# A change to a kernel

A Trainium2 kernel in raw Bass. Each change is traced through the code before it is run; then its result is given, and at the end why.

## The inputs

From the reference program:

~~~python
D_MODEL = 1024
BATCH = 1
SEQ = 256
DEPTH = 1
DEC_BATCH = 8
DEC_SEQ = 1
PAST_LEN = 1024
PAGE_SIZE = 128
GDN_HEADS = 8
GDN_DK = 128
GDN_DV = 128
CONV_WIDTH = 4
GDN_CHUNK = 64
GDN_QK_W = GDN_HEADS * GDN_DK
GDN_V_W = GDN_HEADS * GDN_DV
CONV_DIM = 2 * GDN_QK_W + GDN_V_W
MLA_HEADS = 8
Q_LORA = 512
KV_LORA = 512
QK_NOPE = 128
QK_ROPE = 64
V_HEAD = 128
MLA_V_W = MLA_HEADS * V_HEAD
ROPE_THETA = 10000.0
Q_BLOCK = 128
ATTN_SCALE = (QK_NOPE + QK_ROPE) ** -0.5
N_EXPERTS = 32
TOP_K = 4
D_EXPERT = 1024
SWIGLU_LIMIT = 7.0
SWIGLU_ALPHA = 1.702
EXPERT_BLOCK = 128
NORM_EPS = 1e-6
IN_SIZES = (CONV_DIM, GDN_V_W, GDN_HEADS, GDN_HEADS, Q_LORA, KV_LORA, QK_ROPE, D_MODEL, D_MODEL)
IN_COLS = CONV_DIM + GDN_V_W + 2 * GDN_HEADS + Q_LORA + KV_LORA + QK_ROPE + 2 * D_MODEL
kernel_name = 'hybrid_gdn_mla_moe_adaln_step'
~~~

The reference program's inputs, by name, type and shape:

~~~text
x_prompt: float32 [1, 256, 1024]
x_sample: float32 [8, 1, 1024]
c_prompt: float32 [1, 1024]
c_sample: float32 [8, 1024]
cache_kv: float32 [1, 80, 128, 512]
cache_pe: float32 [1, 80, 128, 64]
state_ssm: float32 [1, 8, 8, 128, 128]
state_conv: float32 [1, 8, 3, 3072]
page_table: int32 [8, 8]
norm_mix_w: float32 [1, 1024]
norm_ffn_w: float32 [1, 1024]
w_ada: float32 [1, 1024, 6144]
b_ada: float32 [1, 6144]
w_in: float32 [1, 1024, 7248]
conv_w: float32 [1, 3072, 4]
A_log: float32 [1, 8]
dt_bias: float32 [1, 8]
gdn_norm_w: float32 [1, 128]
w_o_gdn: float32 [1, 1024, 1024]
q_norm_w: float32 [1, 512]
kv_norm_w: float32 [1, 512]
w_uq: float32 [1, 512, 1536]
w_uk: float32 [1, 8, 512, 128]
w_uv: float32 [1, 8, 512, 128]
w_o_mla: float32 [1, 1024, 1024]
w_out: float32 [1, 1024, 1024]
w_router: float32 [1, 1024, 32]
b_router: float32 [1, 32]
w_gu: float32 [1, 32, 1024, 2048]
b_gu: float32 [1, 32, 2048]
w_dn: float32 [1, 32, 1024, 1024]
b_dn: float32 [1, 32, 1024]
w_ada_final: float32 [1024, 2048]
b_ada_final: float32 [2048]
norm_final_w: float32 [1024]
~~~

## The kernel

This version passes the check below. Parts that the changes do not touch are left out, as marked.

~~~python
from contextlib import ExitStack
import numpy as np
import concourse.bass as bass
from concourse import mybir
F32 = mybir.dt.float32
I32 = mybir.dt.int32
ALU = mybir.AluOpType
ACT = mybir.ActivationFunctionType
AX = mybir.AxisListType.X
AXY = mybir.AxisListType.XY
P = 128
D = 1024
KD = D // P
NPR = 256
NSA = 8
T = NPR + NSA
H = 8
CONVT = 3 * H
RING = 6
CH = 4096
PAGES = 8
NPHYS = 80
LORA = 4
ROPE = 64
SCALE = (128 + 64) ** -0.5
EPS = 1e-6
NEG = -1e30
NE = 32
SLOT = 64
NJ = 48
NJ1 = NJ + 1
LEVELS = 7
MOD_PRE = 10
MOD_GDN = 3
C_ID, C_ONE, C_U, C_STR, C_PERM = 0, 128, 256, 384, 512
C_LEV = 640
C_COS = C_LEV + LEVELS * P
C_SIN = C_COS + T
C_NEG = C_SIN + T
C_IOTA = C_NEG + 384
C_J = C_IOTA + SLOT
C_J64 = C_J + NJ1
C_E = C_J64 + NJ1
C_B8 = C_E + 1
C_EPS = C_B8 + 16
C_TWO = C_EPS + 1
C_OWN = C_TWO + P
C_COL = C_OWN + NSA
NCONST = C_COL + 4 * H - 1
S_NMIX, S_NFFN, S_NFIN = 0, 8, 16
S_NQ, S_NKV, S_NGDN = 24, 28, 32
S_BADA = 33
S_ALOG = S_BADA + 64
S_DT = S_ALOG + 8
S_BR = S_DT + 8
S_CW = S_BR + NE
S_WSM = S_CW + CONVT * 4
WSM = 16 + ROPE + 32
S_CT = S_WSM + KD * WSM
NSMALL = S_CT + KD * 32
ADA, QKV, ADA2, SSM, ZZ, CQ, CKV, UQN, UQR, UV, UK, UKT = 0, 4, 10, 22, 24, 26, 27, 28, 29, 30, 31, 32
KV_AT = (UKT + 1, UKT + 7, UKT + 13, UKT + 19)
OG, GA, GB = KV_AT[0] + 4, KV_AT[1] + 4, KV_AT[2] + 4
UV2 = KV_AT[3] + 4
OM, WO = UV2 + 1, UV2 + 3
NCH = WO + 2
assert NCH % RING == 0
def ada_chunk(i):
    return ADA + i if i < 4 else ADA2 + i - 4
def kv_chunk(b, what):
    return KV_AT[2 * (b // 4) + what] + b % 4
KV_OF = {kv_chunk(b, what): (b, what) for b in range(NSA) for what in range(2)}
def build_program(nc, t):
    ctx = ExitStack()
    with ctx:
        def sb(name, shape, dt=F32):
            return ctx.enter_context(nc.sbuf_tensor(name, shape, dt))
        def sem(name):
            return ctx.enter_context(nc.semaphore(name))
# ... lines 80 to 88 left out
        regC = sb("regC", [P, 10240])
        pages_sb = sb("pages_sb", [1, NSA * PAGES], I32)
        banks = ctx.enter_context(nc.psum_tensor("banks", [P, 8, 512], F32))
# ... lines 92 to 95 left out
        before = con[:, C_STR:C_STR + P]
# ... lines 97 to 102 left out
        convw = small[:, S_CW:S_CW + CONVT * 4].rearrange("p (m j) -> p m j", j=4)
        qkvT = regA[:, :].rearrange("p (m t) -> p m t", t=T)
        oG = regB
        def cut(reg, at, *shape):
            n = 1
            for s in shape:
                n *= s
            v = reg[:, at:at + n]
            if len(shape) == 2:
                v = v.rearrange("p (a b) -> p a b", b=shape[1])
            if len(shape) == 3:
                v = v.rearrange("p (a b c) -> p a b c", b=shape[1], c=shape[2])
            return v
# ... lines 116 to 129 left out
        AT = cut(regC, 0, 2, G4)
# ... lines 131 to 135 left out
        VB = cut(regC, 6144, 2, G4)
        KBG = cut(regC, 7168, 2, G4)
# ... lines 138 to 208 left out
        mrs2 = cut(regC, 6200, T)
        x32 = cut(regC, 0, CONVT, 32)
        krow = cut(regC, 4724, 4, 2, P)
        ksr = cut(regC, 1024, 2, P)
        vnr = cut(regC, 1280, 2, P)
# ... lines 214 to 221 left out
        slot_in = [sem(f"slot_in{i}") for i in range(RING)]
        dve_line = sem("dve_line")
        act_line = sem("act_line")
        root_ready = sem("root_ready")
        sq_ready = sem("sq_ready")
        ss_ready = sem("ss_ready")
        mod_ready = sem("mod_ready")
        mod_evac = sem("mod_evac")
        mod_row = sem("mod_row")
        mod_turned = sem("mod_turned")
        h_ready = sem("h_ready")
        proj_ready = sem("proj_ready")
        proj_evac = sem("proj_evac")
        ab_ready = sem("ab_ready")
        conv_done = sem("conv_done")
        sig_done = sem("sig_done")
        silu_done = sem("silu_done")
        l2sq = sem("l2sq")
        l2ss = sem("l2ss")
        l2done = sem("l2done")
        ab_act = sem("ab_act")
        bg_done = sem("bg_done")
        tr_ready = sem("tr_ready")
        tr_evac = sem("tr_evac")
        stored = sem("stored")
        names = {}
        def stage(name):
            if name not in names:
                names[name] = sem(name)
            return names[name]
        once_steps = {
            "pe_steps": ("ab_made", "cum_ready", "oss_turned", "kpe_ready", "kpe_turned", "qlat_ready", "ltok_ready", "os_ready", "os_turned", "logits_T", "logits"),
            "act_steps": ("x32_ready", "krow_copied", "kpe_copied", "qns_ready", "osr_copied", "os_copied"),
            "dve_steps": ("upad_zero", "cum_read", "kpe_rot", "logits_copied", "v8_ready", "e1h_ready", "m1_ready", "items_ready"),
            "pool_steps": ("x32_zero", "att_zero"),
        }
        def once(name):
            for line, steps in once_steps.items():
                if name in steps:
                    return stage(line), steps.index(name) + 1
        block = ctx.enter_context(nc.Block())
        used = {}
        for i in range(16):
            used[ada_chunk(i)] = (mod_ready, i + 1)
        for i in range(6):
            used[QKV + i] = (proj_ready, 4 * (i + 1))
        for i in range(2):
            used[SSM + i] = (stage(f"ssm_stored{i}"), 16)
        for i in range(2):
            used[ZZ + i] = (stage("z_ready"), 4 * (i + 1))
        used[CQ] = (stage("lat_ready"), 4)
        used[CKV] = (stage("lat_ready"), 8)
        used[UQN] = (stage("q_ready"), 8)
        used[UQR] = (stage("q_ready"), 12)
        used[UK] = (stage("kn_ready"), 8)
        used[UV] = (stage("vt_ready"), 4)
        used[UKT] = once("qlat_ready")
        for b in range(NSA):
            used[kv_chunk(b, 0)] = (stage("st_ready"), b // 4 + 1)
            used[kv_chunk(b, 1)] = (stage("ol_ready"), b // 4 + 1)
        used[UV2] = once("os_ready")
        for i in range(2):
            used[OG + i] = (stage("out_ready"), 4 * (i + 1))
            used[GA + i] = (stage("out_ready"), 8 + 4 * (i + 1))
            used[GB + i] = (stage("out_ready"), 16 + 4 * (i + 1))
            used[OM + i] = (stage("out_ready"), 24 + 4 * (i + 1))
            used[WO + i] = (stage("out_ready"), 32 + 4 * (i + 1))
        arrive = {}
        count = [0] * RING
# ... lines 291 to 294 left out
        def weights(pe, n):
            pe.wait_ge(slot_in[n % RING], arrive[n])
            return ring[n % RING][:, :].rearrange("p (k c) -> p k c", c=512)
        pe_mm = nc.tensor.matmul
        def doubling(c, lv, g):
            return (c * (LEVELS - 1) + lv - 1) * 2 + g + 1
        def chunk_k(n, m, k):
            return ring[n % RING][:, k * 512 + m * P:k * 512 + (m + 1) * P]
# ... lines 303 to 325 left out
        HALF = D // 2
        both = con[0:2, C_TWO:C_TWO + P]
        def number_of_items(eng):
            eng.wait_ge(*once("items_ready"))
            return eng.value_load(items[0:1, 0:1], min_val=1, max_val=NJ)
        def for_items(eng, K, first, item):
            with eng.Fori(first, NE) as j:
                with eng.If(j < K):
                    item(j)
            with eng.If(K > NE):
                with eng.Fori(NE, NJ) as j:
                    with eng.If(j < K):
                        item(j)
        def moe_loads(sp):
            def load(c, e):
                if c < 4:
                    src = wgu[bass.ds(e, 1), :, CH * c:CH * (c + 1)].rearrange("a p n -> p (a n)")
                    sp.dma_start(ring[c][:, :], src).then_inc(slot_in[c], 16)
                else:
                    src = wdn[bass.ds(e, 1), :, 4 * (c - 4):4 * (c - 3), :].rearrange("a p m n -> p (a m) n")
                    sp.dma_start(ring[c][:, :].rearrange("p (m n) -> p m n", m=4), src).then_inc(slot_in[c], 16)
            def load_bias(e):
                sp.dma_start(brow[0:2, :], t["biases"][bass.ds(e, 1), :, :].rearrange("a h n -> h (a n)")).then_inc(brow_in, 16)
# ... lines 349 to 351 left out
            K = number_of_items(sp)
            load_bias(0)
            def item(j):
                e = sp.value_load(items[0:1, bass.ds(j + 1, 1)], min_val=0, max_val=NE - 1)
                for c in range(RING):
                    sp.wait_ge(moe_read, j * 6 + (c - 5))
                    load(c, e)
                load_bias(e)
            for_items(sp, K, 1, item)
        def moe_tensor(pe):
            K = number_of_items(pe)
            def gather(n):
                pe.wait_ge(sel_new, n)
                for i, r in tok_tiles:
                    for y in range(2):
                        mm = pe_mm(bank[2][SLOT * y:SLOT * (y + 1), :], lhsT=self_[0:r, i, :],
                                   rhs=h2tok[0:r, i, 4 * y:4 * y + 4, :].rearrange("p k c -> p (k c)"),
                                   start=(i == 0), stop=(i == 2), skip_group_check=True)
                mm.then_inc(gathered, 1)
            def turn_gathered(n):
                pe.wait_ge(gtok_copied, n)
                for q in range(4):
                    mm = pe_mm(bank[3][:, P * q:P * (q + 1)], lhsT=gtok[:, P * q:P * (q + 1)], rhs=ident, start=True, stop=True)
                mm.then_inc(g_turned, 1)
            def scatter(j):
                pe.wait_ge(ytok_copied, j + 1)
                pe.wait_ge(selT_copied, j + 1)
                for q in range(4):
                    b = (6, 2)[q % 2]
                    if q >= 2:
                        pe.wait_ge(acc_added, j * 4 + q)
                    for y in range(2):
                        r = slice(SLOT * y, SLOT * (y + 1))
                        mm = pe_mm(bank[b + y][:, 0:T], lhsT=ytok[r, P * q:P * (q + 1)], rhs=selT[r, :], start=True, stop=True)
                    mm.then_inc(scattered, 1)
# ... lines 387 to 439 left out
        def moe_scalar(act):
            A = nc.scalar.activation
            K = number_of_items(act)
# ... lines 443 to 463 left out
        LINKS = 2
        def moe_vector(dve, link):
            V = nc.vector
            K = number_of_items(dve)
# ... lines 468 to 471 left out
            def choose(col):
                for i, r in tok_tiles:
                    ins = V.tensor_scalar(self_[0:r, i, :], iota[0:r, :], rr[0:r, i, col], None, ALU.is_equal)
                return ins
            def add(j):
                for q in range(4):
                    b = (6, 2)[q % 2]
                    dve.wait_ge(scattered, j * 4 + (q + 1))
                    pair = acc[:, q::4, :]
                    V.tensor_tensor(pair, pair, banks[:, b:b + 2, 0:T], ALU.add).then_inc(acc_added, 1)
# ... lines 482 to 484 left out
                def after(ins):
                    n[0] += 1
                    ins.then_inc(moe_line, 1)
                    dve.wait_ge(moe_line, j * LINKS + n[0])
# ... lines 489 to 515 left out
            def read_pages(samples):
                for b in samples:
                    phys[b] = [sp.value_load(pages_sb[0:1, b * PAGES + i:b * PAGES + i + 1], min_val=0, max_val=NPHYS - 1) for i in range(PAGES)]
            def load_rotary(b):
                if b >= 4:
                    sp.wait_ge(stage("pe_used"), b - 3)
                for i in range(PAGES):
                    sp.dma_start(peT[b % 4][:, P * i:P * i + P], t["peT"][bass.ds(phys[b][i], 1), :, :].rearrange("a p c -> p (a c)")
                                 ).then_inc(stage(f"pe_in{b % 4}"), 16)
# ... lines 525 to 560 left out
        def _(pe):
# ... lines 562 to 566 left out
            def square_sum(b, k, before):
                pe.wait_ge(sq_ready, before + k + 1)
                return pe_mm(bank[b][:, 0:T], lhsT=ones, rhs=msq2[:, k, :], start=(k == 0), stop=(k == KD - 1))
            def modulate(i, b):
                n = ada_chunk(i)
                weights(pe, n)
                for k in range(KD):
                    for q in range(4):
                        mm = pe_mm(bank[b][32 * q:32 * q + 32, 0:P], lhsT=cT[:, k, :], rhs=chunk_k(n, q, k),
                                   start=(k == 0), stop=(k == KD - 1))
                mm.then_inc(mod_ready, 1)
            def turn_mod(i, b, at=0):
                pe.wait_ge(mod_row, i + 1)
                pe_mm(bank[b][:, at:at + P], lhsT=mrow[:, i % 2, :], rhs=ident, start=True, stop=True).then_inc(mod_turned, 1)
# ... lines 581 to 589 left out
            def row_sum(i, rows=2 * H):
                return con[:, C_COL + 2 * H - 1 - i:C_COL + 2 * H - 1 - i + rows]
            def small_projection(out, weights_of, r):
                for k in range(KD):
                    pe.wait_ge(stage("modulated"), r * KD + k + 1)
                    pe_mm(out[:, 0:NPR], lhsT=weights_of(k), rhs=hT[:, k, 0:NPR], start=(k == 0), stop=(k == KD - 1), skip_group_check=True)
                pe.wait_ge(h_ready, r + 1)
                for k in range(KD):
                    mm = pe_mm(out[:, NPR:T], lhsT=weights_of(k), rhs=hT[:, k, NPR:T], start=(k == 0), stop=(k == KD - 1), skip_group_check=True)
                return mm
# ... lines 600 to 647 left out
            for c in range(2):
                tok = slice(c * P, (c + 1) * P)
                def products(g):
# ... lines 651 to 660 left out
                    for i in range(4):
                        h = 4 * g + i
                        pe_mm(bank[b0 + 2][:, i * P:(i + 1) * P], lhsT=qkvT[:, H + h, tok], rhs=qkvT[:, H + h, tok], start=True, stop=True)
                    for i in range(4):
                        h = 4 * g + i
                        mm = pe_mm(bank[b0 + 3][:, i * P:(i + 1) * P], lhsT=qkvT[:, H + h, tok], rhs=qkvT[:, h, tok], start=True, stop=True)
                    mm.then_inc(stage("gd_prod"), 1)
                if c == 1:
                    pe.wait_ge(stage("gd_out"), 2)
                products(0)
                for g in range(2):
                    for w in range(2):
                        for i in range(4):
                            mm = pe_mm(bank[2 * w + g][:, i * P:(i + 1) * P],
                                       lhsT=qkvT[:, H * (1 + w) + 4 * g + i, tok], rhs=ident,
                                       start=True, stop=True)
                        mm.then_inc(tr_ready, 1)
# ... lines 678 to 681 left out
                for i in range(MOD_GDN + 1):
# ... lines 683 to 686 left out
                    if i >= 1:
                        turn_mod(first + i - 1, 6 + (i - 1) % 2, P * ((i - 1) // 2))
                for lv in range(LEVELS):
                    for g in range(2):
                        q = (c * LEVELS + lv) * 2 + g + 1
                        pe.wait_ge(stage("lt_done"), q)
                        if lv == 0:
                            pe.wait_ge(stage("prep_done"), 2 * c + 2)
# ... lines 695 to 698 left out
                    for g in range(2 if lv else 0):
                        pe.wait_ge(stage("lx_copied"), doubling(c, lv, g))
                        for i in range(4 if lv < LEVELS - 1 else 0):
                            s = slice(i * P, (i + 1) * P)
                            pe_mm(bank[2 + g][:, s], lhsT=XTm[:, g, s], rhs=LTm[:, g, s], start=True, stop=True)
                        for i in range(4):
                            s = slice(i * P, (i + 1) * P)
                            mm = pe_mm(bank[4 + g][:, s], lhsT=LTm[:, g, s], rhs=XTm[:, g, s], start=True, stop=True)
                        mm.then_inc(stage("xlx_done"), 1)
                for g in range(2):
                    pe.wait_ge(stage("x_done"), (c + 1) * 2 * LEVELS if g == 1 else (c + 1) * 2 * LEVELS - 1)
                    for i in range(4):
                        s = slice(i * P, (i + 1) * P)
                        mm = pe_mm(bank[g][:, s], lhsT=XTm[:, g, s], rhs=VB[:, g, s], start=True, stop=True)
                    if c == 1:
                        for i in range(4):
                            s = slice(i * P, (i + 1) * P)
                            mm = pe_mm(bank[2 + g][:, s], lhsT=KBG[:, g, s], rhs=XTm[:, g, s], start=True, stop=True)
                    mm.then_inc(stage("uw_done"), 1)
                if c == 1:
                    for g in range(2):
                        pe.wait_ge(stage("wt_copied"), g + 1)
                        for i in range(4):
                            s = slice(i * P, (i + 1) * P)
                            mm = pe_mm(bank[4 + g][:, s], lhsT=Xm[:, g, s], rhs=Sst[:, g, s], start=True, stop=True)
                        mm.then_inc(stage("ws_done"), 1)
                pe.wait_ge(mod_evac, MOD_PRE + MOD_GDN * (c + 1))
                for g in range(2):
                    pe.wait_ge(stage("vn_done"), 2 * c + g + 1)
                    for i in range(4):
                        s = slice(i * P, (i + 1) * P)
                        mm = pe_mm(bank[6 + g][:, s], lhsT=VB[:, g, s], rhs=Aqk[:, g, s], start=True, stop=(c == 0))
                        if c == 1:
                            mm = pe_mm(bank[6 + g][:, s], lhsT=Sst[:, g, s], rhs=qg[:, g, s], start=False, stop=True)
                    for i in range(4):
                        s = slice(i * P, (i + 1) * P)
                        mm = pe_mm(bank[2 + g][:, s], lhsT=K2[:, g, s], rhs=VB[:, g, s], start=True, stop=True)
                    mm.then_inc(stage("os_done"), 1)
            pe.wait_ge(stage("gd_out"), 4)
            pe.wait_ge(*once("x32_ready"))
            def state_product(w, g, base):
                for y in range(2):
                    for j in range(4):
                        mm = pe_mm(bank[base + y][32 * j:32 * j + 32, :], lhsT=x32[:, w * H + 4 * g + j, :],
                                   rhs=ssm_view[g][:, j, 4 * y:4 * y + 4, :].rearrange("p b v -> p (b v)"), start=True, stop=True)
                return mm
            for g in range(2):
                pe.wait_ge(stage("decayed"), g + 1)
                state_product(1, g, 2 * g).then_inc(stage("sample_products"), 1)
            for w in range(2):
                for g in range(2):
                    for j in range(4):
                        mm = pe_mm(bank[4 + w][32 * j:32 * j + 32, P * g:P * (g + 1)], lhsT=x32[:, (2 - w) * H + 4 * g + j, :],
                                   rhs=ident, start=True, stop=True)
            for j in range(4):
                mm = pe_mm(bank[6][32 * j:32 * j + 32, 0:2], lhsT=ident[0:NSA, 0:32], rhs=beta_tok[0:NSA, 2, j::4], start=True, stop=True)
            mm.then_inc(stage("sample_products"), 1)
            pe.wait_ge(*once("krow_copied"))
            for g in range(2):
                for y in range(2):
                    u = 2 * g + y
                    if u < 2:
                        pe.wait_ge(stage("vnm_ready"), u + 1)
                    else:
                        pe.wait_ge(stage("snew"), u - 1)
                    for j in range(4):
                        mm = pe_mm(bank[4 * y + j][:, :], lhsT=krow[:, j, g, :], rhs=vnm[:, g, 512 * y:512 * y + 512], start=True, stop=True)
                    mm.then_inc(stage("outer"), 1)
            pe.wait_ge(stage("snew"), 4)
            for g in range(2):
                mm = state_product(0, g, 2 * g)
                mm.then_inc(stage("oss_ready"), 1)
            for g in range(2):
                pe.wait_ge(stage("oss_row"), g + 1)
                mm = pe_mm(bank[4][:, P * g:P * (g + 1)], lhsT=ksr[:, g, :], rhs=ident, start=True, stop=True)
            mm.then_inc(once("oss_turned")[0], 1)
            def project_z(m):
                weights(pe, ZZ + m // 4)
                if m >= 4:
                    pe.wait_ge(stage("z_evac"), m - 3)
                for k in range(KD):
                    mm = pe_mm(bank[m % 4][:, 0:T], lhsT=chunk_k(ZZ + m // 4, m % 4, k), rhs=hT[:, k, :], start=(k == 0), stop=(k == KD - 1))
                mm.then_inc(stage("z_ready"), 1)
# ... lines 782 to 818 left out
            for m in range(12):
# ... lines 820 to 823 left out
                W = 1024 if m < 8 else 512
# ... lines 825 to 845 left out
            def keys(h):
                pe.wait_ge(stage("kn_evac"), h - 1) if h >= 2 else pe.wait_ge(stage("q_evac"), 12)
                for k in range(LORA):
                    mm = pe_mm(bank[6 + h % 2][:, 0:NPR], lhsT=wk[:, k, h, :], rhs=latT[:, k, 0:NPR], start=(k == 0), stop=(k == LORA - 1))
                mm.then_inc(stage("kn_ready"), 1)
# ... lines 851 to 1041 left out
        def _(act):
            line = [0]
            def link(ins):
                line[0] += 1
                ins.then_inc(act_line, 1)
                act.wait_ge(act_line, line[0])
            A = nc.scalar.activation
            act.wait_ge(inputs_in, 64)
            A(hT[:, :, :], xT[:, :, :], ACT.Square).then_inc(sq_ready, 1)
            def modulate_prompt(r, out, sh, A9):
                for k in range(KD):
                    act.wait_ge(stage("normed"), r * KD + k + 1)
                    A(out[:, k, 0:NPR], out[:, k, 0:NPR], ACT.Identity, scale=A9[:, k, 0:1], bias=mod[:, sh + k, 0:1]).then_inc(stage("modulated"), 1)
            def root(out, sums, scale):
                return A(out, sums, ACT.Sqrt, scale=scale, bias=con[:, C_EPS:C_EPS + 1])
# ... lines 1057 to 1059 left out
            def mod_rows(i, b):
                act.wait_ge(mod_ready, i + 1)
                if i >= 2:
                    act.wait_ge(mod_turned, i - 1)
                A(mrow[:, i % 2, :], bank[b][:, 0:P], ACT.Copy).then_inc(mod_row, 1)
# ... lines 1065 to 1069 left out
            for m in range(CONVT + 1):
# ... lines 1071 to 1080 left out
                if m >= 1:
                    act.wait_ge(conv_done, m)
                    if m >= 3:
                        act.wait_ge(silu_done, m - 2)
                    A(sigb[:, (m - 1) % 2, 0:NPR], qkvT[:, m - 1, 0:NPR], ACT.Sigmoid).then_inc(sig_done, 1)
                i = m - 2
                if 0 <= i < 2 * H:
                    act.wait_ge(silu_done, i + 1)
                    if i >= 2:
                        act.wait_ge(l2ss, i - 1)
                    A(sqb[:, i % 2, 0:NPR], qkvT[:, i, 0:NPR], ACT.Square).then_inc(l2sq, 1)
            for i in range(4, MOD_PRE):
                mod_rows(i, i % 2)
# ... lines 1094 to 1099 left out
            act.wait_ge(l2ss, 2 * H)
            A(sq_s[:, :, :], qkvT[:, 0:2 * H, NPR:T], ACT.Square).then_inc(l2sq, 1)
            act.wait_ge(l2ss, 2 * H + 1)
            A(rsb[0:2 * H, 0, :], bank[5][0:2 * H, 0:T], ACT.Sqrt, scale=1.0, bias=con[0:2 * H, C_EPS:C_EPS + 1]).then_inc(root_ready, 1)
            link(A(gsc[:, 2, :, :], gsc[:, 1, :, :], ACT.Abs))
            link(A(gsc[:, 2, :, :], gsc[:, 2, :, :], ACT.Exp, scale=-1.0))
            link(A(gcol[:, 0, :], small[:, S_ALOG:S_ALOG + 8], ACT.Exp))
            A(gsc[:, 2, :, :], gsc[:, 2, :, :], ACT.Ln, bias=1.0).then_inc(ab_act, 1)
            for c in range(2):
                if c == 0:
                    act.wait_ge(*once("cum_ready"))
                    A(egB[:, :], bank[6][:, 96:160], ACT.Exp).then_inc(stage("egB_ready"), 1)
                    act.wait_ge(l2done, 2 * H)
                    act.wait_ge(stage("cum_copied"), 1)
                else:
                    act.wait_ge(stage("gd_out"), 2)
                    act.wait_ge(stage("cum_copied"), 2)
                A(gcol[:, 1, :], gcol[:, 0, :], ACT.Exp).then_inc(stage("gexp"), 1)
                A(gcol[:, 4, :], gsc[:, 0, 0, :], ACT.Exp).then_inc(stage("gexp"), 1)
                A(gcol[:, 3, :], gsc[:, 0, 1, :], ACT.Exp).then_inc(stage("gexp"), 1)
                for g in range(2):
                    act.wait_ge(stage("gd_prod"), 2 * c + g + 1)
                    A(XTm[:, g, :], bank[4 - 4 * g][:, :], ACT.Exp).then_inc(stage("eg_done"), 1)
                    act.wait_ge(stage("dif_done"), 2 * c + g + 1)
                    A(LTm[:, g, :], LTm[:, g, :], ACT.Exp).then_inc(stage("dec_done"), 1)
                    if g == 0:
                        for q, (w, x) in enumerate(((0, 0), (1, 0), (0, 1), (1, 1))):
                            act.wait_ge(tr_ready, 4 * c + q + 1)
                            A((K2 if w == 0 else VB)[:, x, :], bank[2 * w + x][:, :], ACT.Copy).then_inc(tr_evac, 1)
                for i in range(MOD_GDN):
                    mod_rows(MOD_PRE + MOD_GDN * c + i, 4 + i % 2)
                for lv in range(1, LEVELS):
                    for g in range(2):
                        act.wait_ge(stage("lx_done"), (c * LEVELS + lv) * 2 + g + 1)
                        A(LTm[:, g, :], bank[g][:, :], ACT.Copy).then_inc(stage("lx_copied"), 1)
                if c == 1:
                    for g in range(2):
                        act.wait_ge(stage("uw_done"), 2 + g + 1)
                        A(Xm[:, g, :], bank[2 + g][:, :], ACT.Copy).then_inc(stage("wt_copied"), 1)
                act.wait_ge(stored, 32)
                for g in range(2):
                    act.wait_ge(stage("os_done"), 2 * c + g + 1)
                    A(oG[:, 4 * g:4 * g + 4, c * P:(c + 1) * P], bank[6 + g][:, :].rearrange("p (h t) -> p h t", h=4),
                      ACT.Copy).then_inc(stage("o_copied"), 1)
            act.wait_ge(stage("gd_out"), 4)
            act.wait_ge(*once("x32_zero"))
            A(x32[:, :, 0:NSA], qkvT[:, :, NPR:T], ACT.Copy).then_inc(once("x32_ready")[0], 1)
            act.wait_ge(stage("sample_products"), 3)
            for j in range(4):
                r = slice(32 * j, 32 * j + 32)
                ins = A(krow[r, j, :, :], bank[5][r, 0:2 * P].rearrange("p (g v) -> p g v", g=2), ACT.Copy)
            ins.then_inc(once("krow_copied")[0], 1)
            act.wait_ge(*once("oss_turned"))
            A(oG[:, :, NPR:T], bank[4][:, 0:2 * P].rearrange("p (h b) -> p h b", h=H)[:, :, 0:NSA], ACT.Copy).then_inc(stage("o_copied"), 1)
            act.wait_ge(stage("o_copied"), 5)
            A(oM[:, :, :], oG[:, :, :], ACT.Square).then_inc(stage("on_sq"), 1)
            act.wait_ge(stage("on_ss"), 1)
            A(ors[0:H, :], bank[6][0:H, 0:T], ACT.Sqrt, scale=1.0 / P, bias=con[0:H, C_EPS:C_EPS + 1]).then_inc(root_ready, 1)
            for m in range(H):
                act.wait_ge(stage("z_ready"), m + 1)
                if m >= 2:
                    act.wait_ge(stage("z_gated"), m - 1)
                A(zsig[:, m % 2, :], bank[m % 4][:, 0:T], ACT.Sigmoid).then_inc(stage("z_sig"), 1)
            for m in range(8):
                act.wait_ge(stage("lat_ready"), m + 1)
                A((cqT if m < 4 else latT)[:, m % 4, :], bank[4 + m % 4][:, 0:T], ACT.Copy).then_inc(stage("lat_evac"), 1)
            act.wait_ge(*once("kpe_ready"))
            A(kpeT[:, :], bank[0][:, 0:T], ACT.Copy).then_inc(once("kpe_copied")[0], 1)
            act.wait_ge(stage("lat_evac"), 8)
            act.wait_ge(stage("z_gated"), H)
            for i in range(2 * LORA):
                if i >= 2:
                    act.wait_ge(stage("lss"), i - 1)
                A(msq[:, i % 2, :], (cqT if i < 4 else latT)[:, i % 4, :], ACT.Square).then_inc(stage("lsq"), 1)
                if i % LORA == LORA - 1:
                    act.wait_ge(stage("lss"), i + 1)
                    root(mrs[:, i // LORA, :], bank[2 + i // LORA][:, 0:T], 1.0 / (LORA * P)).then_inc(root_ready, 1)
            for m in range(12):
                act.wait_ge(stage("q_ready"), m + 1)
                A(qnT[:, m, :] if m < 8 else qpeT[:, m - 8, :], bank[4 + m % 4][:, 0:T], ACT.Copy).then_inc(stage("q_evac"), 1)
            def copy_keys(h):
                act.wait_ge(stage("kn_ready"), h + 1)
                A(knT[:, h, :], bank[6 + h % 2][:, 0:NPR], ACT.Copy).then_inc(stage("kn_evac"), 1)
# ... lines 1183 to 1187 left out
            for h in range(H + 1):
# ... lines 1189 to 1197 left out
                if h >= 1:
# ... lines 1199 to 1204 left out
                    A(oM[:, j, 0:NPR], bank[4 + j % 2][:, 0:NPR], ACT.Copy).then_inc(stage("pa_out"), 1)
            act.wait_ge(*once("att_zero"))
            A(qnS[:, :, 0:NSA], qnT[:, :, NPR:T], ACT.Copy).then_inc(once("qns_ready")[0], 1)
            act.wait_ge(*once("qlat_ready"))
# ... lines 1209 to 1219 left out
            def evacuate(first, last):
                for m in range(first, last):
                    act.wait_ge(stage("out_ready"), m + 1)
                    b = bank[4 + m % 2][:, 0:T]
                    if m < 8:
                        A(yA[:, m, :], b, ACT.Copy).then_inc(stage("out_evac"), 1)
                    elif m < 16:
                        if m >= 10:
                            act.wait_ge(stage("gated"), m - 9)
                        A(gsig[:, m % 2, :], b, ACT.Sigmoid).then_inc(stage("gate_sig"), 1)
                    else:
                        A(gB[:, m - 16, :], b, ACT.Sigmoid).then_inc(stage("gate_sig"), 1)
# ... lines 1232 to 1280 left out
        def _(dve):
            line = [0]
            V = nc.vector
            def link(ins):
                line[0] += 1
                ins.then_inc(dve_line, 1)
                dve.wait_ge(dve_line, line[0])
            def norm_mod(r, x, out, sc, sh, nw, rs, A9):
                link(V.scalar_tensor_tensor(A9, mod[:, sc:sc + KD, :], 1.0,
                                            small[:, nw:nw + KD].unsqueeze(2).to_broadcast([P, KD, 9]), ALU.add, ALU.mult))
                dve.wait_ge(root_ready, (1, 6, 7)[r])
                link(V.reciprocal(rs, rs))
                for k in range(KD):
                    V.tensor_tensor(out[:, k, :], x[:, k, :], rs, ALU.mult).then_inc(stage("normed"), 1)
                dve.wait_ge(stage("normed"), (r + 1) * KD)
                link(V.tensor_tensor(out[:, :, NPR:T], out[:, :, NPR:T], A9[:, :, 1:9], ALU.mult))
                dve.wait_ge(stage("modulated"), (r + 1) * KD)
                V.tensor_tensor(out[:, :, NPR:T], out[:, :, NPR:T], mod[:, sh:sh + KD, 1:9], ALU.add).then_inc(h_ready, 1)
                dve.wait_ge(h_ready, r + 1)
# ... lines 1300 to 1303 left out
            def mod_bias(i, b, at=0):
                dve.wait_ge(mod_turned, i + 1)
                V.tensor_tensor(mod[:, 4 * i:4 * i + 4, :], bank[b][:, at:at + P].rearrange("p (m c) -> p m c", c=32)[:, :, 0:9],
                                small[:, S_BADA + 4 * i:S_BADA + 4 * i + 4].unsqueeze(2).to_broadcast([P, 4, 9]),
                                ALU.add).then_inc(mod_evac, 1)
# ... lines 1309 to 1313 left out
            for m in range(CONVT + 1):
                if m < CONVT:
                    dve.wait_ge(proj_evac, m + 1)
                    u = upad[:, m % 3, :]
                    y = qkvT[:, m, 0:NPR]
                    link(V.tensor_scalar(y, u[:, 0:NPR], convw[:, m, 0:1], None, ALU.mult))
                    for j in range(1, 3):
                        link(V.scalar_tensor_tensor(y, u[:, j:j + NPR], convw[:, m, j:j + 1], y, ALU.mult, ALU.add))
                    V.scalar_tensor_tensor(y, u[:, 3:3 + NPR], convw[:, m, 3:4], y, ALU.mult, ALU.add).then_inc(conv_done, 1)
                if m >= 1:
                    dve.wait_ge(sig_done, m)
                    V.tensor_tensor(qkvT[:, m - 1, 0:NPR], qkvT[:, m - 1, 0:NPR], sigb[:, (m - 1) % 2, 0:NPR], ALU.mult).then_inc(silu_done, 1)
            for i in range(4, MOD_PRE):
                mod_bias(i, 2 + i % 2)
# ... lines 1328 to 1336 left out
            dve.wait_ge(sig_done, CONVT + 1)
            V.tensor_tensor(qkvT[:, :, NPR:T], smt[:, 0, :, :], smt[:, 1, :, :], ALU.mult).then_inc(silu_done, 1)
            dve.wait_ge(ab_ready, 1)
            dve.wait_ge(dve_line, line[0])
# ... lines 1341 to 1349 left out
            for i in range(2 * H):
                dve.wait_ge(l2ss, 2 * H + 2 + i)
                V.scalar_tensor_tensor(qkvT[:, i, :], qkvT[:, i, :], P ** -0.5 if i < H else 1.0, bank[4 + i % 2][:, 0:T], ALU.mult, ALU.mult).then_inc(l2done, 1)
                dve.wait_ge(l2done, i + 1)
            dve.wait_ge(ab_act, 2)
# ... lines 1355 to 1366 left out
            for c in range(2):
                if c == 1:
                    dve.wait_ge(stage("gd_out"), 2)
                link(V.tensor_copy(gcol[:, 0, :], cumc[:, c, 0:8]))
                link(V.tensor_copy(gsc[:, 0, 0, :], cumc[:, c, 8:16]))
# ... lines 1372 to 1374 left out
                for g in range(2):
                    b0 = 4 - 4 * g
                    hs = slice(4 * g, 4 * g + 4)
                    def heads(v):
                        return v.rearrange("p (h t) -> p h t", h=4)
                    def col(v):
                        return v.unsqueeze(2).to_broadcast([P, 4, P])
                    def row(v):
                        return v.unsqueeze(1).to_broadcast([P, 4, P])
# ... lines 1384 to 1386 left out
                    V.tensor_scalar(LTm[:, g, :], LTm[:, g, :], 0.0, None, ALU.min).then_inc(stage("dif_done"), 1)
                    link(V.tensor_tensor(heads(qg[:, g, :]), heads(XTm[:, g, :]), qkvT[:, hs, c * P:(c + 1) * P], ALU.mult))
                    dve.wait_ge(stage("dec_done"), 2 * c + g + 1)
                    link(V.tensor_tensor(heads(LTm[:, g, :]), heads(LTm[:, g, :]), row(upto), ALU.mult))
# ... lines 1391 to 1404 left out
                for i in range(MOD_GDN):
                    mod_bias(MOD_PRE + MOD_GDN * c + i, 6 + i % 2, P * (i // 2))
                for lv in range(LEVELS):
                    mask = con[:, C_LEV + lv * P:C_LEV + (lv + 1) * P]
                    for g in range(2):
                        q = (c * LEVELS + lv) * 2 + g + 1
                        if lv == 1:
                            dve.wait_ge(stage("lx_done"), q - 2)
# ... lines 1413 to 1415 left out
                        elif lv >= 2:
# ... lines 1417 to 1419 left out
                            dve.wait_ge(stage("x_done"), q - 2)
                        V.tensor_tensor(heads(LTm[:, g, :]), heads(AT[:, g, :]), row(mask), ALU.mult).then_inc(stage("lt_done"), 1)
                for g in range(2):
                    dve.wait_ge(stage("xlx_done"), doubling(c, LEVELS - 1, g))
                    V.tensor_tensor(XTm[:, g, :], XTm[:, g, :], bank[4 + g][:, :], ALU.subtract).then_inc(stage("x_done"), 1)
                for g in range(2):
# ... lines 1426 to 1432 left out
                for g in range(2):
                    dve.wait_ge(stage("os_done"), 2 * c + g + 1)
                    dve.wait_ge(stage("o_copied"), 2 * c + g + 1)
                    if c == 1:
                        link(V.tensor_tensor(heads(Sst[:, g, :]), heads(Sst[:, g, :]), col(gcol[:, 4, 4 * g:4 * g + 4]), ALU.mult))
                        V.tensor_tensor(Sst[:, g, :], Sst[:, g, :], bank[2 + g][:, :], ALU.add).then_inc(stage("gd_out"), 1)
                    else:
                        V.tensor_copy(Sst[:, g, :], bank[2 + g][:, :]).then_inc(stage("gd_out"), 1)
                    dve.wait_ge(stage("gd_out"), 2 * c + g + 1)
            own = con[:, C_OWN:C_OWN + NSA].unsqueeze(2).to_broadcast([P, NSA, P])
            def own_rows(g, out):
                link(V.tensor_tensor(stmp[:, :].rearrange("p (b v) -> p b v", b=NSA),
                                     banks[:, 2 * g:2 * g + 2, :].rearrange("p y (b v) -> p (y b) v", b=4), own, ALU.mult))
                return V.tensor_reduce(out, stmp[:, :].rearrange("p (b v) -> p v b", b=NSA), AX, ALU.add)
# ... lines 1447 to 1456 left out
            for u in range(4):
                g, y = u // 2, u % 2
                dve.wait_ge(stage("outer"), u + 1)
                S = ssm_view[g][:, :, 4 * y:4 * y + 4, :].rearrange("p h b v -> p h (b v)")
# ... lines 1461 to 1475 left out
            def rotate(x, turned):
                link(V.tensor_tensor(rot[:, :], turned, sinT, ALU.mult))
                link(V.tensor_tensor(x, x, cosT, ALU.mult))
                return V.tensor_tensor(x, x, rot[:, :], ALU.add)
# ... lines 1480 to 1497 left out
            def normalise(j):
                dve.wait_ge(stage("pa_exp"), j + 1)
                st = mstat[:, j % 2, :]
                link(V.reciprocal(st[:, 6:8], st[:, 4:6]))
                link(V.tensor_scalar(mp[j % 2][:, 0:P], mp[j % 2][:, 0:P], st[:, 6:7], None, ALU.mult))
                V.tensor_scalar(mp[j % 2][:, P:384], mp[j % 2][:, P:384], st[:, 7:8], None, ALU.mult).then_inc(stage("pa_probs"), 1)
# ... lines 1504 to 1595 left out
            link(V.tensor_copy(gateT[0:NE, :], bank[0][0:NE, 0:T]))
            V.scalar_tensor_tensor(m1T[0:NE, :], bank[6][0:NE, 0:T], cntc[0:NE, 3:4], maskT[0:NE, :], ALU.add, ALU.mult).then_inc(once("m1_ready")[0], 1)
            dve.wait_ge(stage("route"), 3)
            link(V.tensor_copy(items[0:1, 1:1 + NJ1], bank[7][0:1, 8:8 + NJ1]))
            V.tensor_copy(items[0:1, 0:1], bank[7][0:1, 2:3]).then_inc(once("items_ready")[0], 1)
            dve.wait_ge(stage("route"), 4)
            for i, n in ((0, P), (1, P), (2, NSA)):
                link(V.tensor_tensor(rr[0:n, i, :], bank[1][0:n, NJ1 * i:NJ1 * (i + 1)], con[0:n, C_J64:C_J64 + NJ1], ALU.subtract))
                ins = V.tensor_copy(gg[0:n, i, :], bank[2][0:n, NJ1 * i:NJ1 * (i + 1)])
                if i < 2:
                    link(ins)
                else:
                    ins.then_inc(stage("rg_copied"), 1)
            dve.wait_ge(stage("rg_copied"), 1)
            dve.wait_ge(*once("items_ready"))
            moe_vector(dve, link)
            link(V.tensor_tensor(acc[:, :, NPR:T], acc[:, :, NPR:T], mod[:, 40:48, 1:9], ALU.mult))
            link(V.tensor_tensor(xT[:, :, NPR:T], xT[:, :, NPR:T], acc[:, :, NPR:T], ALU.add))
            for m in range(KD):
                V.scalar_tensor_tensor(xT[:, m, 0:NPR], acc[:, m, 0:NPR], mod[:, 40 + m, 0:1], xT[:, m, 0:NPR], ALU.mult, ALU.add).then_inc(stage("x2_ready"), 1)
            dve.wait_ge(stage("x2_ready"), KD)
            norm_mod(2, xT[:, :, :], yout[:, :, :], 56, 48, S_NFIN, mrs2[:, :], modA2[:, :, :])
        @block.gpsimd
        def _(pool):
            pool.wait_ge(h_ready, 1)
            pool.wait_ge(silu_done, CONVT + 1)
            pool.wait_ge(proj_evac, CONVT)
            pool.dma_start(t["o_convp"], convp[:, :, :]).then_inc(stored, 16)
            pool.dma_start(t["o_convs"], samp[:, :, :, :]).then_inc(stored, 16)
            pool.wait_ge(stage("egB_ready"), 1)
            for g in range(2):
                pool.wait_ge(slot_in[(SSM + g) % RING], arrive[SSM + g])
                S = ssm_view[g].rearrange("p h b v -> p (h b) v")
                nc.gpsimd.tensor_tensor(S, S, egB[:, 32 * g:32 * g + 32].unsqueeze(2).to_broadcast([P, 32, P]), ALU.mult).then_inc(stage("decayed"), 1)
            pool.wait_ge(stage("gd_out"), 4)
            nc.gpsimd.memset(krow[:, :, :, :], 0.0)
            nc.gpsimd.memset(x32[:, :, :], 0.0).then_inc(once("x32_zero")[0], 1)
            pool.dma_start(t["o_ssmp"], Sst[:, :, :]).then_inc(stage("ssmp_stored"), 16)
            for i in range(2):
                pool.wait_ge(stage("snew"), 2 * i + 2)
                pool.wait_ge(stage("oss_ready"), 2)
                pool.dma_start(t["o_ssms"][i, :, :], ring[(SSM + i) % RING][:, :]).then_inc(stage(f"ssm_stored{i}"), 16)
            pool.wait_ge(*once("kpe_rot"))
            pool.dma_start(t["o_kpe"], kpeT[0:ROPE, :]).then_inc(stored, 16)
            pool.wait_ge(stage("lat_normed"), 2)
            pool.dma_start(t["o_lat"], latT[:, :, :]).then_inc(stored, 16)
            pool.wait_ge(stage("pa_ready"), 8)
            nc.gpsimd.memset(regC[:, 2376:4424], 0.0)
            nc.gpsimd.memset(regC[:, mlat:mlat + 512], 0.0).then_inc(once("att_zero")[0], 1)
            pool.wait_ge(stage("merged"), KD)
            nc.gpsimd.memset(acc[:, :, :], 0.0).then_inc(acc_added, 1)
            pool.wait_ge(h_ready, 3)
            pool.dma_start(t["o_y"], yout[:, :, :]).then_inc(stored, 16)
            pool.wait_ge(stored, 80)
            pool.wait_ge(stage("ssm_stored0"), 16)
            pool.wait_ge(stage("ssm_stored1"), 16)
            pool.wait_ge(stage("ssmp_stored"), 16)
Q0, Z0, B0, CQ0, CKV0, KPE0, GA0, GB0 = 0, 3072, 4096, 4112, 4624, 5136, 5200, 6224
def wp_index(n):
    if n < SSM:
        return n
    return n - 2 - sum(c < n for c in KV_OF)
def lay_out(i):
    f = np.float32
    def cols(w, c0, n):
        w = w[:, c0:c0 + 512 * n].reshape(-1, P, n, 512)
        return w.transpose(2, 1, 0, 3).reshape(n, P, -1)
    def vec(v):
        return v.reshape(-1, P).T
    w_in = i["w_in"][0]
    w_uq = i["w_uq"][0].reshape(LORA, P, H, 192)
# ... lines 1667 to 1686 left out
    con[:, C_PERM:C_PERM + P] = n[:, None] == (n[None] ^ 32)
    for lv in range(LEVELS):
        b = 1 << lv
        con[:, C_LEV + lv * P:C_LEV + (lv + 1) * P] = ((n[:, None] // (2 * b) == n[None] // (2 * b))
# ... lines 1691 to 1745 left out
OUTS = {
# ... lines 1747 to 1749 left out
def kernel(**inputs):
# ... lines 1751 to 1754 left out
    t = {k: nc.dram_tensor(k, v.shape, mybir.dt.from_np(v.dtype), kind="ExternalInput").ap() for k, v in arrays.items()}
    for k, shape in OUTS.items():
        t[k] = nc.dram_tensor(k, shape, F32, kind="ExternalOutput").ap()
    build_program(nc, t)
    r = run_bass_kernel_spmd(nc, [arrays], core_ids=[0]).results[0]
    def rows(v):
        return v.transpose(2, 1, 0).reshape(v.shape[2], -1)
# ... lines 1762 to 1770 left out
~~~

## The check

Each version is built for the chip and then run in the instruction-level simulator with its race detector on. The run must end, and the outputs must be finite and agree with the reference within bounds. A version can fail by a data race, a semaphore race, a deadlock, NaN or inf, wrong values, a read of memory that it has not written, or a refusal by the build. The simulator fills memory that was never written with NaN and refuses most reads of bytes that still belong to an earlier tile. The race detector takes semaphore waits and drains, with what follows from them, as order. Queue order serves between TensorE's matmuls and transposes, except in the row-tile case below; on another engine it does not order a compute instruction's write after an earlier compute instruction's read, whatever the distance. It also counts as data races, when nothing orders them, two engines on one PSUM bank and 32-partition quadrant, reads included; two matmuls from different row tiles of one tiling mode into one bank and quadrant; and two Pool instructions in which different Q7 cores both read or both write the same 16 partitions, the cores being counted from each operand's start partition. A wait on an engine's compute instruction covers its earlier compute instructions. Most reads of SBUF or PSUM bytes last written under another tensor's name are refused, padding included.

## Change 1, to the kernel above

~~~diff
--- before.py
+++ after.py
@@ -734,7 +734,6 @@
                         s = slice(i * P, (i + 1) * P)
                         mm = pe_mm(bank[2 + g][:, s], lhsT=K2[:, g, s], rhs=VB[:, g, s], start=True, stop=True)
                     mm.then_inc(stage("os_done"), 1)
-            pe.wait_ge(stage("gd_out"), 4)
             pe.wait_ge(*once("x32_ready"))
             def state_product(w, g, base):
                 for y in range(2):
@@ -744,6 +743,8 @@
                 return mm
             for g in range(2):
                 pe.wait_ge(stage("decayed"), g + 1)
+                if g == 1:
+                    pe.wait_ge(stage("gd_out"), 4)
                 state_product(1, g, 2 * g).then_inc(stage("sample_products"), 1)
             for w in range(2):
                 for g in range(2):
@@ -1136,14 +1137,13 @@
                     for g in range(2):
                         act.wait_ge(stage("uw_done"), 2 + g + 1)
                         A(Xm[:, g, :], bank[2 + g][:, :], ACT.Copy).then_inc(stage("wt_copied"), 1)
+                    act.wait_ge(*once("x32_zero"))
+                    A(x32[:, :, 0:NSA], qkvT[:, :, NPR:T], ACT.Copy).then_inc(once("x32_ready")[0], 1)
                 act.wait_ge(stored, 32)
                 for g in range(2):
                     act.wait_ge(stage("os_done"), 2 * c + g + 1)
                     A(oG[:, 4 * g:4 * g + 4, c * P:(c + 1) * P], bank[6 + g][:, :].rearrange("p (h t) -> p h t", h=4),
                       ACT.Copy).then_inc(stage("o_copied"), 1)
-            act.wait_ge(stage("gd_out"), 4)
-            act.wait_ge(*once("x32_zero"))
-            A(x32[:, :, 0:NSA], qkvT[:, :, NPR:T], ACT.Copy).then_inc(once("x32_ready")[0], 1)
             act.wait_ge(stage("sample_products"), 3)
             for j in range(4):
                 r = slice(32 * j, 32 * j + 32)
@@ -1627,7 +1627,7 @@
                 pool.wait_ge(slot_in[(SSM + g) % RING], arrive[SSM + g])
                 S = ssm_view[g].rearrange("p h b v -> p (h b) v")
                 nc.gpsimd.tensor_tensor(S, S, egB[:, 32 * g:32 * g + 32].unsqueeze(2).to_broadcast([P, 32, P]), ALU.mult).then_inc(stage("decayed"), 1)
-            pool.wait_ge(stage("gd_out"), 4)
+            pool.wait_ge(stage("lt_done"), 4 * LEVELS)
             nc.gpsimd.memset(krow[:, :, :, :], 0.0)
             nc.gpsimd.memset(x32[:, :, :], 0.0).then_inc(once("x32_zero")[0], 1)
             pool.dma_start(t["o_ssmp"], Sst[:, :, :]).then_inc(stage("ssmp_stored"), 16)
~~~

### Trace

1. The diff, hunk by hunk.
 - PE: `pe.wait_ge(stage("gd_out"), 4)` leaves the place before `x32_ready`.
 - PE: the same wait returns inside the `decayed` loop for g == 1 only, so `state_product(1, 0, 0)` into banks 0 and 1 may run earlier.
 - ACT: the `x32` copy moves into c == 1, after `wt_copied` and before the `os_done` copies. Its `gd_out` 4 wait goes.
 - Pool: `gd_out` 4 becomes `lt_done` 4 * LEVELS = 28. It stands before the memsets of `krow` (regC 4724..5747) and `x32` (regC 0..767) and before the store of `Sst`.

2. Can the new waits be met? On DVE, `lt_done` rises once per (c, lv, g): q = 1 for (0,0,0), q = 14 for (0,6,1), q = 15 for (1,0,0), q = 28 for (1,6,1). Pool's 28 is therefore the last one. ACT waits for `x32_zero` (pool_steps, 1) after `wt_copied` 2. Pool reaches its memsets after `egB_ready` and two ring arrivals. Chunks 22 and 23 use slots 4 and 5, whose previous chunks 16 and 17 are `mod_ready` 11 and 12, in c = 0. No cycle appears in the printed lines.

3. Shared step numbers: `x32_ready` is act_steps value 1 and `krow_copied` is 2. The moved copy still comes before the krow copy on ACT, and inside `if c == 1` it runs once. The values stay 1 then 2.

4. Does the x32 memset meet live bytes? `AT = cut(regC, 0, 2, G4)` overlaps regC 0..767. The last printed read of `AT` is `heads(AT[:, g, :])` with `lt_done`, at q = 28. That wait covers DVE's earlier instructions, so this overlap is ordered as far as printed. Other users in lines 1426 to 1432 are left out.

5. Does the krow memset meet live bytes? regC 4724..5747 lies between `AT` (from 0) and `VB` (6144). The tensors cut in lines 131 to 135 are left out. PE still reads `K2`, `Aqk`, `qg` and `XTm` after `lt_done` 28, for `uw_done` and `os_done`, and one of them may lie there. That is left open.

6. PSUM: `state_product(1, 0, 0)` writes banks 0 and 1. These held the c == 1 `XTm` x `VB` products, whose DVE reader is in the omitted lines before `vn_done`. PE has waited for `vn_done` 4 before it issues `os_done` 4. Banks 2 and 3, written for g == 1, are read by DVE in `V.tensor_tensor(Sst..., bank[2 + g]..., ALU.add)`, and PE now waits for `gd_out` 4 first. Banks 4 to 6 follow that same wait, and DVE reached `gd_out` 4 only after `o_copied` 4. These close.

7. ACT's lost wait: its next instruction after the loop waits for `sample_products` 3, which PE issues after `gd_out` 4. The moved copy reads `qkvT[:, :, NPR:T]`, the sample columns, while the chunk products use columns 0..255. ACT is ordered well enough there.

8. What else did Pool's old wait protect? After the memsets comes `pool.dma_start(t["o_ssmp"], Sst[:, :, :])`, with no further wait in front. In the old code `gd_out` 4 put it after DVE's final update. Who writes `Sst` in c == 1? DVE does, in `link(V.tensor_tensor(heads(Sst[:, g, :]), ..., ALU.mult))` and then in the add that raises `gd_out` to 3 and 4. Both follow `os_done` 3 and 4, which follow `uw_done`, `wt_copied`, `ws_done` and `vn_done`, all later than `lt_done` 28.

9. Might some chain order the DMA before those writes, or after them? Pool's knowledge at issue is `lt_done` 28. DVE's path to the updates waits for `os_done` and `o_copied`. The c == 1 ACT copies do follow `x32_zero`, so `o_copied` 3 implies that the memset is done, but not that the DMA issued after it has read its source. `ssmp_stored` is waited for only at Pool's end in the printed lines. The Trainium skill's DMA page gives the completion semaphore as the ordering a kernel author has, and no waiter for it stands before the DVE writes. The DMA's read of all of `Sst` and DVE's in-place multiply and add are unordered.

10. Weighing: the `Sst` store against DVE's c == 1 writes is an unordered pair on every schedule, since the waits are static. The likely timing would also store the c = 0 state, a wrong `o_ssmp`, but the race detector should object when the accesses occur. The krow overlap could add an earlier race of the same class. No deadlock or build rule stands before it. The forecast is a data race.

Verdict before the run: it fails with a data race (chance of passing: 3 in 100).

### Result

The version failed with a data race.

~~~text
RaceCondition: Single-core race (core 0)
READ(regC) without proper synchronization with prior op WRITE(regC) which is Pool instruction #10, but this READ is only synchronized with Pool instructions through #4.
Prior Instruction I-7239 :  PL Memset wait:S[lt_done]>=28 out=[dt.float32@regC_set+4724:[[10240, 128], [1, 1024]]] mode=Const constant=0 
Current Instruction I-3077 :  PE Matmult out=[dt.float32@banks_set+3072:[[4096, 128], [1, 128]]] in=[dt.float32@regC_set+5120:[[10240, 128], [1, 128]], dt.float32@regC_set+9216:[[10240, 128], [1, 128]]] start_tensor_calc=False stop_tensor_calc=True tile_size=(128, 128) tile_position=(0, 0) 
~~~

## Trying a fix

Step 5 left this overlap open. Pool's memset #10, released by `lt_done` 28, clears regC 4724..5747. The PE read is of 5120..5247, into `banks` 3072 = 6 * 512, with start False and stop True: the c == 1, g == 0 product of `Sst` and `qg`. The 5120 operand is likely `qg`; the parent cleared `krow` before storing `Sst`. `lt_done` 28 precedes that product; PE is synchronized with Pool only through #4. The changed Pool wait set this off, and also freed the `Sst` store of steps 8 and 9. Both need `gd_out` 4, while the `x32` memset can stay early. Since `x32_zero` then no longer covers `krow`'s clearing, ACT's `krow` copy needs its own Pool step.

~~~diff
--- before.py
+++ after.py
@@ -254,5 +254,5 @@
             "act_steps": ("x32_ready", "krow_copied", "kpe_copied", "qns_ready", "osr_copied", "os_copied"),
             "dve_steps": ("upad_zero", "cum_read", "kpe_rot", "logits_copied", "v8_ready", "e1h_ready", "m1_ready", "items_ready"),
-            "pool_steps": ("x32_zero", "att_zero"),
+            "pool_steps": ("x32_zero", "krow_zero", "att_zero"),
         }
         def once(name):
@@ -1146,4 +1146,5 @@
                       ACT.Copy).then_inc(stage("o_copied"), 1)
             act.wait_ge(stage("sample_products"), 3)
+            act.wait_ge(*once("krow_zero"))
             for j in range(4):
                 r = slice(32 * j, 32 * j + 32)
@@ -1629,6 +1630,7 @@
                 nc.gpsimd.tensor_tensor(S, S, egB[:, 32 * g:32 * g + 32].unsqueeze(2).to_broadcast([P, 32, P]), ALU.mult).then_inc(stage("decayed"), 1)
             pool.wait_ge(stage("lt_done"), 4 * LEVELS)
-            nc.gpsimd.memset(krow[:, :, :, :], 0.0)
             nc.gpsimd.memset(x32[:, :, :], 0.0).then_inc(once("x32_zero")[0], 1)
+            pool.wait_ge(stage("gd_out"), 4)
+            nc.gpsimd.memset(krow[:, :, :, :], 0.0).then_inc(once("krow_zero")[0], 1)
             pool.dma_start(t["o_ssmp"], Sst[:, :, :]).then_inc(stage("ssmp_stored"), 16)
             for i in range(2):
~~~

`gd_out` 4 follows `os_done` 4 and both `Sst` updates, so the `krow` memset and the store come after them. ACT passes `x32_zero` before the copies that `gd_out` needs, so no cycle arises, and Pool's increments stay ordered. `att_zero` becomes 3 through `once`. The remaining risk is the early `x32` memset over `AT`, should a left-out line read those bytes after `lt_done` 28. A pass is likelier than not. Chance of passing: 80 in 100.

The patched version passed the check.

The run confirms that the message is gone and that no other fault showed; the hunks were not tested apart, and the patched version was not run on a chip. It cures the fault: the `x32` clear, its copy and the first state product stay early, while the `krow` clear and the `Sst` store give up their early start. "Both need `gd_out` 4" is true of the store; `os_done` 4 would order the printed `qg` read. The place of `qg` is a guess at left-out lines, marked likely.

## Why change 1 failed

Accesses on two engines to the same SBUF bytes, at least one of them a write, need an order that semaphore waits or drains give; the check takes these as order, and the Trainium skill's overview calls unsynced access to the same memory a real hazard. Before the change, `gd_out` 4 followed `os_done` 4, so PE had finished reading before Pool cleared `krow`, and `x32_zero`, raised after that clear, also covered it for ACT. A chip could read zeros in place of the operand at 5120, likely `qg` (not run).

The trace in hindsight. The forecast of a data race was right, but it rested on another pair: steps 8 to 10 decided on the `Sst` store against DVE's c == 1 updates, while the message names the `krow` clear. Step 5 had the right range and listed `qg` among the tensors still read, but left it open, since the cuts in between are left out; the result settles that doubt. Step 10 ranked that pair only as a possible earlier race. The `Sst` pair is unordered by the printed lines and likely a second fault, not run separately; the patched version lacks it, since `gd_out` 4 stands before the store. Steps 4 and 6 rested partly on left-out readers, of `AT` and of banks 0 and 1; the patched version keeps both early accesses and passed.

To carry over. When a wait in front of several instructions is replaced by an earlier one, list the bytes each of them writes or reads and find, on every engine, the last access that must come before: a read or a write before a write, a write before a read, and besides these the pairs on one PSUM bank and quadrant, or between two Pool instructions, that the check also counts as races. Move only those that may start early, and give a consumer of the others its own step where its old wait no longer covers them.
